# A change to a kernel

A Trainium2 kernel in Tile. Each change is traced through the code before it is run; then its result is given, and at the end why.

## The inputs

From the reference program:

~~~python
D_MODEL = 1024
BATCH = 1
SEQ = 512
DEPTH = 2
RW_HEADS = 8
RW_HEAD_DIM = 64
RW_WIDTH = RW_HEADS * RW_HEAD_DIM
RW_DECAY_RANK = 64
RW_ICLR_RANK = 64
RW_GATE_RANK = 128
RW_COLS = 3 * RW_WIDTH + RW_DECAY_RANK + RW_ICLR_RANK + RW_GATE_RANK
RW_GN_EPS = 64e-5
RET_HEADS = 4
RET_QK_DIM = 64
RET_V_DIM = 128
RET_QK_WIDTH = RET_HEADS * RET_QK_DIM
RET_V_WIDTH = RET_HEADS * RET_V_DIM
RET_COLS = 2 * RET_QK_WIDTH + 2 * RET_V_WIDTH
RET_CHUNK = 128
ROPE_BASE = 10000.0
SG_GROUPS = 4
SG_CHUNK = 128
SG_WIDTH = 512
SG_GROUP_DIM = SG_WIDTH // SG_GROUPS
SG_COLS = 2 * SG_WIDTH
N_BRANCH = 3
BRANCH_WIDTH = 512
GATE_COLS = N_BRANCH * D_MODEL
IN_COLS = RW_COLS + RET_COLS + SG_COLS + GATE_COLS
D_FF = 2816
CONV_WIDTH = 3
EPS = 1e-6
kernel_name = "hybrid_rwkv7_retention_sgu_gated_merge"
~~~

The reference program's inputs, by name, type and shape:

~~~text
x: float32 [1, 512, 1024]
norm1_g: float32 [2, 1024]
w_in: float32 [2, 1024, 7424]
rw_mu: float32 [2, 1792]
rw_w0: float32 [2, 512]
rw_w_up: float32 [2, 64, 512]
rw_a0: float32 [2, 512]
rw_a_up: float32 [2, 64, 512]
rw_g_up: float32 [2, 128, 512]
rw_k_k: float32 [2, 512]
rw_k_a: float32 [2, 512]
rw_r_k: float32 [2, 8, 64]
rw_lnx_g: float32 [2, 8, 64]
rw_lnx_b: float32 [2, 8, 64]
sg_ln_g: float32 [2, 512]
sg_ln_b: float32 [2, 512]
sg_w_s: float32 [2, 4, 128, 128]
sg_b: float32 [2, 4, 128]
w_branch: float32 [2, 3, 512, 1024]
w_out: float32 [2, 1024, 1024]
norm2_g: float32 [2, 1024]
ffn_w_up: float32 [2, 1024, 5632]
ffn_conv_w: float32 [2, 3, 5632]
ffn_conv_b: float32 [2, 5632]
ffn_w_down: float32 [2, 2816, 1024]
final_g: float32 [1024]
~~~

## The kernel

This version passes the check below.

~~~python
import math
from contextlib import ExitStack
import numpy as np
import concourse.bass as bass
from concourse import mybir
F32 = mybir.dt.float32
F32R = mybir.dt.float32r
AF = mybir.ActivationFunctionType
ALU = mybir.AluOpType
AX = mybir.AxisListType
ADD, SUB, MUL, POW, MAX = ALU.add, ALU.subtract, ALU.mult, ALU.pow, ALU.max
L = 2
D = 1024
S = 512
NC = 4
NFF = 22
DFF = 2816
RWC, RETC, SGC = 1792, 1536, 1024
NU, NR, NFP = 33, 16, 39
FILL = (10, 2, 1)
EXP_HALF = math.exp(-0.5)
PC = {}
_o = 0
for _n, _w in (("n1", 8), ("mu", 14), ("kk", 4), ("ka", 4), ("a0", 4), ("w0", 4), ("rk", 4), ("lg", 4), ("lb", 4),
               ("n2", 8), ("cw0", 44), ("cw1", 44), ("cw2", 44), ("cb", 44), ("fg", 8)):
    PC[_n] = _o
    _o += _w
NPC = _o
CC = {}
_o = 0
for _n, _w in (("ident", 128), ("gmask", 128), ("le", 128), ("bones", 128), ("ones", 1), ("bones2", 2), ("rmask", 512), ("kdec", 4), ("rdec", 2), ("mhalf", 32)):
    CC[_n] = _o
    _o += _w
NCC = _o
class Emit:
    def __init__(self, ctx, tc, a):
        self.tc, self.nc, self.a = tc, tc.nc, a
        tp = lambda n, b, **k: ctx.enter_context(tc.tile_pool(name=n, bufs=b, **k))
        self.cp = tp("cp", 1)
        self.wp = tp("wp", 2)
        self.up = tp("up", NU)
        self.rg = tp("rg", NR)
        self.sp = tp("sp", 2)
        self.pa = tp("pa", 2, space=bass.MemoryType.PSUM)
        self.ps = tp("ps", 5, space=bass.MemoryType.PSUM)
        self.pf = tp("pf", 1, space=bass.MemoryType.PSUM)
        self.dp = tp("dp", 1, space=bass.MemoryType.DRAM)
        self.cnt = 0
    def nm(self, s):
        self.cnt += 1
        return f"{s}_{self.cnt}"
    def u(self, shape=(128, 512), dt=F32, n="u"):
        return self.up.tile(list(shape), dt, name=self.nm(n), tag="u")
    def acc(self, shape=(128, 512)):
        return self.pa.tile(list(shape), F32, name=self.nm("acc"), tag="acc")
    def sm(self, shape=(128, 512)):
        return self.ps.tile(list(shape), F32, name=self.nm("sm"), tag="sm")
    def fs(self, shape=(128, 512)):
        return self.pf.tile(list(shape), F32, name=self.nm("fs"), tag="fs")
    def small(self, shape, n="s", bufs=None):
        kw = {} if bufs is None else {"bufs": bufs}
        return self.sp.tile(list(shape), F32, name=self.nm(n), tag=n, **kw)
    def rw(self, shape, n, bufs):
        return self.rwp.tile(list(shape), F32, name=self.nm(n), tag=n, bufs=bufs)
    def r(self, shape=(128, 512), dt=F32, n="r"):
        return self.rg.tile(list(shape), dt, name=self.nm(n), tag="r")
    def wunit(self, src, n=512):
        nc = self.nc
        raw = self.wp.tile([128, 512], F32, name=self.nm("wr"), tag="wr", bufs=3)
        hi = self.wp.tile([128, 512], F32R, name=self.nm("wh"), tag="wh")
        lo = self.wp.tile([128, 512], F32R, name=self.nm("wl"), tag="wl")
        with self.tc.high_priority():
            nc.sync.dma_start(raw[:, :n], src)
            nc.scalar.copy(hi[:, :n], raw[:, :n])
            nc.vector.tensor_tensor(lo[:, :n], raw[:, :n], hi[:, :n], op=SUB)
        return hi, lo
    def split(self, src, al=None):
        al = al or self.u
        hi, lo = al(dt=F32R, n="hi"), al(dt=F32R, n="lo")
        self.nc.scalar.copy(hi, src)
        self.nc.vector.tensor_tensor(lo, src, hi, op=SUB)
        return hi, lo
    def mm3(self, ps, w, x, start, stop):
        (wh, wl), (xh, xl) = w, x
        mm = self.nc.tensor.matmul
        mm(ps, wh, xl, start=start, stop=False)
        mm(ps, wh, xh, start=False, stop=False)
        mm(ps, wl, xh, start=False, stop=stop)
    def matF(self, ps, src, xs):
        for _ in self.matFg(ps, src, xs):
            pass
    def matFg(self, ps, src, xs):
        K = len(xs)
        for k0 in range(0, K, 4):
            nk = min(4, K - k0)
            hi, lo = self.wunit(src[:, k0 * 128:(k0 + nk) * 128], nk * 128)
            for j in range(nk):
                k = k0 + j
                sl = slice(j * 128, j * 128 + 128)
                self.mm3(ps, (hi[:, sl], lo[:, sl]), xs[k], k == 0, k == K - 1)
            yield
    def colF(self, l, idx):
        ps = self.acc()
        self.matF(ps, self.a["wall"][l, idx], self.h)
        return ps
    def blkT(self, l, idx):
        nc = self.nc
        pss = [self.acc((128, 2, 256)), self.acc((128, 2, 256))]
        for q in range(4):
            wh, wl = self.wunit(self.a["wall"][l, idx + q // 2][:, (q % 2) * 512:(q % 2) * 512 + 512])
            for b in range(2):
                for j in range(2):
                    k = 2 * q + j
                    xh, xl = self.h[k]
                    ws = slice(j * 256, j * 256 + 256)
                    for e in range(2):
                        o = pss[b][:, e, :]
                        ts = slice((2 * b + e) * 128, (2 * b + e) * 128 + 128)
                        nc.tensor.matmul(o, xl[:, ts], wh[:, ws], start=k == 0 and e == 0, stop=False, skip_group_check=True)
                        nc.tensor.matmul(o, xh[:, ts], wh[:, ws], start=False, stop=False, skip_group_check=True)
                        nc.tensor.matmul(o, xh[:, ts], wl[:, ws], start=False, stop=k == 7, skip_group_check=True)
            yield
        return pss
    def norm_add(self, st, xj, gname=None):
        nc, V = self.nc, self.nc.vector
        j = len(st["z"])
        if gname is not None:
            g = self.p(gname, j)
            hi, lo = self.u(dt=F32R, n="hi"), self.u(dt=F32R, n="lo")
            nc.scalar.activation(hi, xj, AF.Copy, scale=g)
            V.scalar_tensor_tensor(lo, xj, g, hi, op0=MUL, op1=SUB)
            st["z"].append((hi, lo))
        else:
            st["z"].append(None)
        sq = self.u(n="sq")
        nc.scalar.activation(sq, xj, AF.Square)
        if st["acc"] is not None:
            V.tensor_tensor(sq, st["acc"], sq, op=ADD)
        st["acc"] = sq
    def norm_new(self):
        return {"z": [], "acc": None}
    def norm_end(self, st):
        nc, V = self.nc, self.nc.vector
        pt = self.sm((128, 4))
        for c in range(NC):
            nc.tensor.matmul(pt[:, c:c + 1], st["acc"][:, c * 128:c * 128 + 128], self.c("ones")[:, 0:1], start=True, stop=True)
        ms = self.small((128, 4), "ms")
        V.tensor_scalar(ms, pt, 1.0 / D, 1e-6, op0=MUL, op1=ADD)
        rs = self.small((128, 4), "rs")
        nc.gpsimd.tensor_tensor(rs, ms, self.c("mhalf")[:, 0:4], op=POW)
        pb = self.sm()
        for c in range(NC):
            nc.tensor.transpose(pb[:, c * 128:c * 128 + 128], rs[:, c:c + 1].to_broadcast([128, 128]), self.c("ident"))
        rb = self.small((128, 512), "rsF", bufs=1)
        nc.scalar.copy(rb, pb)
        self.rsT, self.rsF = rs, rb
        self.h = st["z"]
    def c(self, n):
        i = list(CC).index(n)
        end = list(CC.values())[i + 1] if i + 1 < len(CC) else NCC
        return self.con[:, CC[n]:end]
    def p(self, n, j):
        return self.pc[:, PC[n] + j:PC[n] + j + 1]
    def run(self):
        nc, tc, a, V = self.nc, self.tc, self.a, self.nc.vector
        self.con = self.cp.tile([128, NCC], F32, name="con")
        self.load_pc(0)
        st = self.norm_new()
        xs = [self.u(n="x") for _ in range(8)]
        with tc.high_priority():
            for j in range(8):
                (nc.gpsimd if j % 2 else nc.sync).dma_start(xs[j], a["xT"][:, j, :])
        for j in range(8):
            self.norm_add(st, xs[j], "n1")
        nc.scalar.dma_start(self.con, a["con"])
        self.rst = self.cp.tile([128, 512], F32, name="rst")
        self.bonesR = self.cp.tile([128, 128], F32R, name="bonesR")
        xd = [a["xT"][:, j, :] for j in range(8)]
        for l in range(L):
            self.norm_end(st)
            mg = self.mixer(l)
            st = self.norm_new()
            x = self.wout(l, mg, xd, st)
            self.norm_end(st)
            act = self.ffn_up(l)
            st = self.norm_new()
            x, xd = self.ffn_down(l, act, x, st)
            if l == L - 1:
                self.finish(l, act, x, st["acc"])
            self.rp.__exit__(None, None, None)
    def load_pc(self, l):
        self.pc = self.sp.tile([128, NPC], F32, name=self.nm("pc"), tag="pc")
        with self.tc.high_priority():
            self.nc.scalar.dma_start(self.pc, self.a["pcols"][l])
    def mixer(self, l):
        with self.tc.tile_pool(name=f"rw{l}", bufs=1) as rp:
            self.rwp = rp
            self.filler = self.fillers(l)
            st = self.rwkv(l)
        self.rp = self.tc.tile_pool(name=f"ff{l}", bufs=NFP)
        self.fp = self.rp.__enter__()
        yrw = self.rwkv_out(l, *st)
        for _ in self.filler:
            pass
        mg = self.merge(l, 1, self.yret, None)
        mg = self.merge(l, 2, self.ysg, mg)
        th = self.gate(l, 0)
        return self.merge(l, 0, yrw, mg, th)
    def fillers(self, l):
        yield from self.retention(l)
        yield from self.sgu(l)
    def fill(self, n):
        for _ in range(n):
            next(self.filler, None)
    def f(self, shape=(128, 512), dt=F32, n="a"):
        return self.fp.tile(list(shape), dt, name=self.nm(n), tag="a")
    def rwkv(self, l):
        nc, V, A, a = self.nc, self.nc.vector, self.nc.scalar, self.a
        T, P = nc.tensor, nc.gpsimd
        q8 = lambda t: t.rearrange("p (c t) -> p c t", t=64)
        pcol = lambda n, w: self.pc[:, PC[n]:PC[n] + w]
        omu = self.small((128, 14), "omu")
        V.tensor_scalar(omu, pcol("mu", 14), -1.0, 1.0, op0=MUL, op1=ADD)
        haw = self.small((128, 8), "haw")
        V.tensor_scalar(haw, pcol("a0", 8), 0.5, None, op0=MUL)
        hka = self.small((128, 4), "hka")
        V.tensor_scalar(hka, pcol("ka", 4), 0.5, None, op0=MUL)
        oka = self.small((128, 4), "oka")
        V.tensor_scalar(oka, pcol("ka", 4), -0.5, 1.0, op0=MUL, op1=ADD)
        nkk = self.small((128, 4), "nkk")
        V.tensor_scalar(nkk, pcol("kk", 4), -0.5, None, op0=MUL)
        n2 = self.small((128, 32), "n2")
        wua = self.u(n="wua")
        nc.scalar.dma_start(wua, a["wua"][l])
        Wh, Wl = self.split(wua)
        def col(m):
            ps = self.colF(l, m)
            p = self.r(n="rwp")
            V.tensor_tensor(p, ps, self.rsF, op=MUL)
            t = self.r(n="rwc")
            A.activation(t, p, AF.Identity, scale=omu[:, m:m + 1])
            V.scalar_tensor_tensor(t[:, 1:], p[:, :511], self.p("mu", m), t[:, 1:], op0=MUL, op1=ADD)
            return t
        wa = col(12)
        A.activation(wa[0:64, :], wa[0:64, :], AF.Tanh)
        Xh, Xl = self.split(wa)
        GB = self.rwp.tile([128, 32, 128], F32, name=self.nm("GB"))
        F = self.rwp.tile([128, 4, 8], F32, name=self.nm("F"))
        ub = self.rwp.tile([128, 4, 2, 64], F32, name=self.nm("UB"))
        nc.gpsimd.memset(ub, 0.0)
        hv = [slice(0, 64), slice(64, 128)]
        AG, BK, Vf, bv = [], [], [], []
        kc, rc = [], []
        def cols3(m):
            kc.append(col(4 + m))
            rc.append(col(m))
            Vf.append(col(8 + m))
        def prep(m):
            k, r, v = kc[m], rc[m], Vf[m]
            ms = slice(m * 128, m * 128 + 128)
            pL, pA = self.sm(), self.sm()
            for i in range(3):
                w, x = (Wh, Wh, Wl)[i], (Xl, Xh, Xh)[i]
                for ks, o in ((slice(64, 128), pA), (slice(0, 64), pL)):
                    T.matmul(o, w[ks, ms], x[ks, :], start=i == 0, stop=i == 2)
            ag = self.rw((128, 2, 8, 128), "ag", 4)
            bk = self.rw((128, 8, 2, 64), "bk", 4)
            t1, t2, t3 = [self.rw((128, 2, 512), "cs", 3) for _ in range(3)]
            ld, cm = t1[:, 0, :], t1[:, 1, :]
            ci, tha = t2[:, 0, :], t2[:, 1, :]
            kkn = t3[:, 0, :]
            A.activation(kkn, k, AF.Square, scale=self.p("kk", m))
            pn = self.sm((128, 8))
            for c in range(8):
                for h in range(2):
                    T.matmul(pn[hv[h], c:c + 1], kkn[:, c * 64:c * 64 + 64], self.c("bones2")[:, h:h + 1], start=True, stop=True, skip_group_check=True)
            nm = n2[:, 8 * m:8 * m + 8]
            V.tensor_scalar(nm, pn, 1e-24, None, op0=MAX)
            V.reciprocal(nm, nm)
            A.activation(ld, pL, AF.Tanh, scale=0.5, bias=haw[:, 4 + m:5 + m])
            V.tensor_scalar(ld, ld, -0.5 * EXP_HALF, -0.5 * EXP_HALF, op0=MUL, op1=ADD)
            V.tensor_tensor_scan(ci, self.rst, ld, 0.0, op0=MUL, op1=ADD)
            V.tensor_tensor(q8(cm), q8(ci), q8(ci)[:, :, 31:32].to_broadcast([128, 8, 64]), op=SUB)
            V.tensor_tensor(ld, cm, ld, op=SUB)
            Eout, Ein, Eex = ci, cm, ld
            A.activation(Eout, cm, AF.Exp, scale=-1.0)
            A.activation(Eex, ld, AF.Exp)
            A.activation(Ein, cm, AF.Exp)
            f = F[:, m, 0:7]
            V.reciprocal(f, Eex[:, 64:512:64])
            V.tensor_tensor(f, f, Ein[:, 63:511:64], op=MUL)
            A.activation(tha, pA, AF.Tanh, scale=0.5, bias=haw[:, m:m + 1])
            for h in range(2):
                P.tensor_tensor(ag[hv[h], h, :, 64:128], q8(r)[hv[h]], q8(Ein)[hv[h]], op=MUL)
            for h in range(2):
                V.scalar_tensor_tensor(ag[hv[h], h, :, 0:64], q8(k)[hv[h]], self.p("kk", m)[hv[h]], q8(Eex)[hv[h]], op0=MUL, op1=MUL)
            V.scalar_tensor_tensor(kkn, tha, 1.0, k, op0=ADD, op1=MUL)
            A.activation(tha, tha, AF.Identity, scale=hka[:, m:m + 1], bias=oka[:, m:m + 1])
            for h in range(2):
                V.scalar_tensor_tensor(bk[hv[h], :, h, :], q8(kkn)[hv[h]], nkk[hv[h], m:m + 1], q8(Eout)[hv[h]], op0=MUL, op1=MUL)
            kp = k
            V.tensor_tensor(kp, k, tha, op=MUL)
            for h in range(2):
                V.tensor_tensor(bk[hv[h], :, 1 - h, :], q8(kp)[hv[h]], q8(Eout)[hv[h]], op=MUL)
            gm = self.c("gmask").unsqueeze(1).to_broadcast([128, 4, 128])
            for g in range(2):
                pgs = [self.sm((128, 4, 128)) for _ in range(2)]
                for j in range(4):
                    c = 4 * g + j
                    for h in range(2):
                        T.matmul(pgs[h][:, j, :], bk[hv[h], c, :, :].rearrange("p a t -> p (a t)"), ag[hv[h], h, c, :], start=True, stop=True)
                for h in range(2):
                    o = 1 - h
                    V.tensor_tensor(GB[hv[h], 8 * m + 4 * g:8 * m + 4 * g + 4, :], pgs[h][hv[h]], gm[hv[h]], op=MUL)
                    d = ag[hv[o], h, 4 * g:4 * g + 4, :]
                    A.copy(d, pgs[h][hv[o]])
                    P.tensor_tensor(d, d, gm[hv[o]], op=MUL)
            d = bk[:, 0:7].rearrange("p c a t -> p c (a t)")
            P.tensor_tensor(d, d, f.unsqueeze(2).to_broadcast([128, 7, 128]), op=MUL)
            V.scalar_tensor_tensor(kp, r, self.p("rk", m), kp, op0=MUL, op1=MUL)
            kh, kl = self.split(kp, self.r)
            pbn = self.sm()
            T.matmul(pbn, self.bonesR, kl, start=True, stop=False)
            T.matmul(pbn, self.bonesR, kh, start=False, stop=True)
            V.tensor_tensor(kp, v, pbn, op=MUL)
            AG.append(ag); BK.append(bk); bv.append(kp)
        if l == 0:
            V.memset(self.rst, 1.0)
            V.memset(self.rst[:, 0:512:64], 0.0)
            A.copy(self.bonesR, self.c("bones"))
        cols3(0)
        cols3(1)
        prep(0)
        cols3(2)
        prep(1)
        cols3(3)
        prep(2)
        gd = col(13)
        prep(3)
        A.activation(gd, gd, AF.Tanh, scale=0.5)
        V.tensor_scalar(gd, gd, 0.5, 0.5, op0=MUL, op1=ADD)
        self.solve(GB, n2)
        W, yT = [None] * 8, []
        fS = None
        def vpair(c):
            pv = self.sm((128, 4, 128))
            for m in range(4):
                T.transpose(pv[:, m, :], Vf[m][:, c * 64:c * 64 + 128], self.c("ident"))
            wp = self.rw((128, 2, 4, 2, 64), "cs", 3)
            for i in range(2):
                W[c + i] = wp[:, i]
                for h in range(2):
                    A.copy(W[c + i][hv[1 - h], :, h, :], pv[hv[i], :, 64 * h:64 * h + 64])
        vpair(0)
        for h in range(2):
            P.memset(W[0][hv[h], :, h, :], 0.0)
        for c in range(8):
            if c % 2 == 0:
                y = self.r(n="y")
            elif c < 7:
                vpair(c + 1)
            w = W[c]
            if c < 7:
                pb = self.sm((128, 4, 128))
                for m in range(4):
                    T.transpose(pb[:, m, :], BK[m][:, c, :, :].rearrange("p a t -> p (a t)"), self.c("ident"))
                if c % 2 == 0:
                    bts = self.rw((128, 2, 4, 128), "cs", 3)
                bt = bts[:, c % 2]
                A.copy(bt, pb)
            self.fill(FILL[2])
            px, py = self.sm((128, 4, 64)), self.sm((128, 4, 64))
            for o, i in ((px, 0), (py, 64)):
                for m in range(4):
                    for h in range(2):
                        T.matmul(o[hv[h], m, :], AG[m][:, h, c, i:i + 64], w[:, m, h, :], start=m == 0, stop=i == 0, skip_group_check=True)
            A.copy(ub[hv[0], :, 0, :], px[hv[0]])
            V.tensor_copy(ub[hv[1], :, 1, :], px[hv[1]])
            self.fill(FILL[2])
            pu = self.sm((128, 2, 4, 64))
            for m in range(4):
                for h in range(2):
                    T.matmul(pu[hv[h], 0, m, :], GB[:, 8 * m + c, 0:64], ub[:, m, h, :], start=m == 0, stop=True, skip_group_check=True)
            A.copy(w[hv[0], :, 0, :], pu[hv[0], 0])
            V.tensor_copy(w[hv[1], :, 1, :], pu[hv[1], 0])
            for h in range(2):
                P.tensor_copy(ub[hv[h], :, h, :], w[hv[h], :, h, :])
            self.fill(FILL[2])
            if c < 7:
                for m in range(4):
                    for h in range(2):
                        T.matmul(pu[hv[h], 1, m, :], bt[:, m, hv[h]], w[:, m, h, :], start=False, stop=True, skip_group_check=True)
                wn = W[c + 1]
                for h in range(2):
                    d = wn[hv[h], :, h, :]
                    if c == 0:
                        V.tensor_copy(d, pu[hv[h], 1])
                    else:
                        V.tensor_tensor(d, pu[hv[h], 1], fS[hv[h]], op=ADD)
                if c < 6:
                    fS = self.rw((128, 4, 64), "fS", 2)
                    for h in range(2):
                        P.tensor_tensor(fS[hv[h]], wn[hv[h], :, h, :], F[hv[h], :, c + 1:c + 2].to_broadcast([64, 4, 64]), op=MUL)
            for m in range(4):
                for h in range(2):
                    T.matmul(py[hv[h], m, :], GB[:, 8 * m + c, 64:128], ub[:, m, h, :], start=False, stop=True, skip_group_check=True)
            yr = hv[c % 2]
            for h in range(2):
                A.copy(y[yr].rearrange("p (m h d) -> p m h d", h=2, d=64)[:, :, h, :], py[hv[h]])
            if c % 2 == 0:
                continue
            h8 = lambda t: t.rearrange("p (h d) -> p h d", d=64)
            s1 = self.small((128, 8), "s1")
            V.tensor_reduce(s1, h8(y), axis=AX.X, op=ADD)
            V.tensor_scalar(s1, s1, 1.0 / 64, None, op0=MUL)
            V.tensor_tensor(h8(y), h8(y), s1.unsqueeze(2).to_broadcast([128, 8, 64]), op=SUB)
            sq = self.r(n="ysq")
            A.activation(sq, y, AF.Square)
            s2 = self.small((128, 8), "s2")
            V.tensor_reduce(s2, h8(sq), axis=AX.X, op=ADD)
            V.tensor_scalar(s2, s2, 1.0 / 64, 64e-5, op0=MUL, op1=ADD)
            rs = self.small((128, 8), "rs8")
            nc.gpsimd.tensor_tensor(rs, s2, self.c("mhalf")[:, 0:8], op=POW)
            V.tensor_tensor(h8(y), h8(y), rs.unsqueeze(2).to_broadcast([128, 8, 64]), op=MUL)
            yT.append(y)
        return yT, bv, gd
    def rwkv_out(self, l, yT, bv, gd):
        nc, V, A, T, a = self.nc, self.nc.vector, self.nc.scalar, self.nc.tensor, self.a
        gup = self.f()
        nc.scalar.dma_start(gup, a["gup"][l])
        gw, gx = self.split(gup, self.f), self.split(gd, self.f)
        out = []
        for m in range(4):
            ms = slice(m * 128, m * 128 + 128)
            pt = self.sm()
            for c in range(NC):
                T.transpose(pt[:, c * 128:c * 128 + 128], yT[c][:, ms], self.c("ident"))
            t = self.f(n="yF")
            A.activation(t, pt, AF.Identity, scale=self.p("lg", m), bias=self.p("lb", m))
            V.tensor_tensor(t, t, bv[m], op=ADD)
            pg = self.sm()
            self.mm3(pg, (gw[0][:, ms], gw[1][:, ms]), gx, True, True)
            V.tensor_tensor(t, t, pg, op=MUL)
            out.append(self.split(t, self.f))
        return out
    def solve(self, G, n2):
        V, A, T = self.nc.vector, self.nc.scalar, self.nc.tensor
        flat = lambda t: t.rearrange("p t s -> p (t s)")
        NS = self.rw((128, 32, 32), "cs", 3)
        TS = self.rw((128, 32, 32), "cs", 3)
        TMP = self.rwp.tile([128, 288], F32, name=self.nm("TMP"))
        V.memset(TS, 0.0)
        V.memset(flat(TS)[:, 0:1024:33], 1.0)
        grp = [(b, h, slice(64 * b + 32 * h, 64 * b + 32 * h + 32), slice(64 * h + 32 * b, 64 * h + 32 * b + 32)) for b in range(2) for h in range(2)]
        blk = lambda b, R: G[R, :, 32 * b:32 * b + 32].rearrange("p u t -> p t u")
        for b, h, P, R in grp:
            V.transpose(NS[P, :, :], blk(b, R))
        nu = TMP[:, 256:288]
        for b, h, P, R in grp:
            V.transpose(nu[P, :], n2[R, :])
        V.tensor_tensor(NS, NS, nu.unsqueeze(1).to_broadcast([128, 32, 32]), op=MUL)
        for k in range(31):
            r, c = 31 - k, k + 1
            tmp = TMP[:, :r * c].rearrange("p (r c) -> p r c", c=c)
            V.tensor_tensor(tmp, NS[:, k + 1:, k:k + 1].to_broadcast([128, r, c]),
                            TS[:, k:k + 1, :c].to_broadcast([128, r, c]), op=MUL)
            V.tensor_tensor(TS[:, k + 1:, :c], TS[:, k + 1:, :c], tmp, op=ADD)
        V.tensor_tensor(TS, TS, nu.unsqueeze(2).to_broadcast([128, 32, 32]), op=MUL)
        TD = self.rw((128, 32, 32), "cs", 3)
        for h in range(2):
            V.transpose(TD[64 * h:64 * h + 32].rearrange("p u s -> p s u"), TS[32 * h:32 * h + 32].rearrange("p t s -> p s t"))
        for b, h, P, R in grp:
            V.transpose(blk(b, R), TS[P, :, :])
        lo = [slice(64 * h, 64 * h + 32) for h in range(2)]
        hi = [slice(64 * h + 32, 64 * h + 64) for h in range(2)]
        self.fill(FILL[0])
        for g in range(2):
            self.fill(FILL[1])
            us = range(16 * g, 16 * g + 16)
            zs = self.r((128, 16, 32), n="zs")
            z = [self.sm((128, 16, 32)) for _ in range(2)]
            for i, u in enumerate(us):
                for h in range(2):
                    T.matmul(z[h][hi[h], i, :], G[lo[h], u, 32:64], TD[lo[h], u, :], start=True, stop=True)
            for h in range(2):
                A.copy(zs[hi[h]], z[h][hi[h]])
            pt = [self.sm((128, 16, 32)) for _ in range(2)]
            for i, u in enumerate(us):
                for h in range(2):
                    T.matmul(pt[h][lo[h], i, :], zs[hi[h], i, :], G[hi[h], u, 32:64], start=True, stop=True)
            for h in range(2):
                A.copy(G[lo[h], 16 * g:16 * g + 16, 32:64], pt[h][lo[h]])
    def retention(self, l):
        nc, V, A, T, a = self.nc, self.nc.vector, self.nc.scalar, self.nc.tensor, self.a
        ident, rsT = self.c("ident"), self.rsT
        qkF = []
        kd = []
        for blk in range(2):
            pss = yield from self.blkT(l, 14 + 2 * blk)
            tabC, tabS = self.u((128, 4, 128)), self.u((128, 4, 128))
            nc.scalar.dma_start(tabC, a["rot"][:, 2 * blk])
            nc.scalar.dma_start(tabS, a["rot"][:, 2 * blk + 1])
            ro = []
            for hf in range(2):
                s = self.u((128, 2, 256), n="qs")
                for e in range(2):
                    A.activation(s[:, e, :], pss[hf][:, e, :], AF.Identity, scale=rsT[:, 2 * hf + e:2 * hf + e + 1])
                src = s.rearrange("p c (h e d) -> p (c h) e d", e=2, d=32)
                Cc = tabC[:, 2 * hf:2 * hf + 2, :].rearrange("p c (h d) -> p (c h) d", d=32)
                Ss = tabS[:, 2 * hf:2 * hf + 2, :].rearrange("p c (h d) -> p (c h) d", d=32)
                o = self.u((128, 2, 256), n="ro")
                ov = o.rearrange("p c (h e d) -> p (c h) e d", e=2, d=32)
                b = self.u((128, 8, 2, 32), n="rb_")
                V.tensor_tensor(ov, src, Cc.unsqueeze(2).to_broadcast([128, 8, 2, 32]), op=MUL)
                V.tensor_tensor(b[:, :, 0, :], src[:, :, 1, :], Ss, op=MUL)
                V.tensor_tensor(b[:, :, 1, :], src[:, :, 0, :], Ss, op=MUL)
                V.tensor_tensor(ov[:, :, 0, :], ov[:, :, 0, :], b[:, :, 0, :], op=SUB)
                V.tensor_tensor(ov[:, :, 1, :], ov[:, :, 1, :], b[:, :, 1, :], op=ADD)
                ro.append(o)
                if blk == 1:
                    kk = self.u((128, 2, 256), n="kd")
                    V.tensor_tensor(kk.rearrange("p c (h d) -> p c h d", d=64), o.rearrange("p c (h d) -> p c h d", d=64),
                                    self.c("kdec").unsqueeze(1).unsqueeze(3).to_broadcast([128, 2, 4, 64]), op=MUL)
                    kd.append(kk)
            fs = []
            for j in range(2):
                pt = self.fs()
                for c in range(NC):
                    T.transpose(pt[:, c * 128:c * 128 + 128], ro[c // 2][:, c % 2, j * 128:j * 128 + 128], ident)
                t = self.u(n="qkF")
                A.copy(t, pt)
                fs.append(t)
            qkF.append(fs)
        qF, kF = qkF
        vt = []
        for b in range(2):
            pss = yield from self.blkT(l, 18 + 2 * b)
            row = []
            for hf in range(2):
                t = self.u((128, 2, 256), n="vt")
                for e in range(2):
                    A.activation(t[:, e, :], pss[hf][:, e, :], AF.Identity, scale=rsT[:, 2 * hf + e:2 * hf + e + 1])
                row.append(t)
            vt.append(row)
        vget = lambda h, c: vt[h % 2][c // 2][:, c % 2, (h // 2) * 128:(h // 2) * 128 + 128]
        yg = []
        for b in range(2):
            pss = yield from self.blkT(l, 22 + 2 * b)
            row = []
            for hf in range(2):
                g = self.u((128, 2, 256), n="sgg")
                for e in range(2):
                    A.activation(g[:, e, :], pss[hf][:, e, :], AF.Identity, scale=rsT[:, 2 * hf + e:2 * hf + e + 1])
                th = self.u((128, 2, 256), n="sth")
                A.activation(th, g, AF.Tanh, scale=0.5)
                V.scalar_tensor_tensor(g, th, 1.0, g, op0=ADD, op1=MUL)
                row.append(g)
            yg.append(row)
        R = None
        for c in range(NC):
            cs = slice(c * 128, c * 128 + 128)
            scs = []
            for e in range(2):
                pS = self.fs((128, 2, 128))
                ks = slice(64 * e, 64 * e + 64)
                for j in range(2):
                    T.matmul(pS[:, j, :], kF[j][ks, cs], qF[j][ks, cs], start=True, stop=True)
                sc = self.u((128, 2, 128), n="sc")
                V.tensor_tensor(sc, pS, self.c("rmask")[:, 256 * e:256 * e + 256].rearrange("p (h i) -> p h i", i=128), op=MUL)
                scs.append(sc)
            for e in range(2):
                pO = self.fs((128, 2, 128))
                ks = slice(64 * e, 64 * e + 64)
                for j in range(2):
                    T.matmul(pO[:, j, :], scs[e][:, j, :], vget(2 * j + e, c), start=True, stop=c == 0)
                    if c > 0:
                        T.matmul(pO[:, j, :], qF[j][ks, cs], R[ks, j, :], start=False, stop=True)
                y = self.u((128, 2, 128), n="ry")
                A.copy(y, pO)
                sq = self.u((128, 2, 128), n="rsq")
                A.activation(sq, y, AF.Square)
                ss = self.small((128, 2), "rss")
                V.tensor_reduce(ss, sq, axis=AX.X, op=ADD)
                V.tensor_scalar(ss, ss, 4.0 / 128, 4e-6, op0=MUL, op1=ADD)
                rr = self.small((128, 2), "rrr")
                nc.gpsimd.tensor_tensor(rr, ss, self.c("mhalf")[:, 0:2], op=POW)
                for j in range(2):
                    o = yg[e][c // 2][:, c % 2, j * 128:j * 128 + 128]
                    V.scalar_tensor_tensor(o, y[:, j, :], rr[:, j:j + 1], o, op0=MUL, op1=MUL)
            if c < NC - 1:
                pk = self.fs((128, 2, 128))
                for h in range(4):
                    hs = slice(64 * (h % 2), 64 * (h % 2) + 64)
                    T.matmul(pk[hs, h // 2, :], kd[c // 2][:, c % 2, h * 64:h * 64 + 64], vget(h, c), start=True, stop=True)
                Rn = self.small((128, 2, 128), "R")
                if c == 0:
                    V.tensor_copy(Rn, pk)
                else:
                    for j in range(2):
                        V.scalar_tensor_tensor(Rn[:, j, :], R[:, j, :], self.c("rdec")[:, j:j + 1], pk[:, j, :], op0=MUL, op1=ADD)
                R = Rn
            yield
        out = []
        for h in range(4):
            pt = self.fs()
            for c in range(NC):
                T.transpose(pt[:, c * 128:c * 128 + 128], yg[h % 2][c // 2][:, c % 2, (h // 2) * 128:(h // 2) * 128 + 128], ident)
            out.append(self.split(pt))
        self.yret = out
    def sgu(self, l):
        nc, V, A, T, a = self.nc, self.nc.vector, self.nc.scalar, self.nc.tensor, self.a
        vg = [self.u(n="sgv") for _ in range(NC)]
        for b in range(2):
            pss = yield from self.blkT(l, 30 + 2 * b)
            for c in range(NC):
                A.activation(vg[c][:, b * 256:b * 256 + 256], pss[c // 2][:, c % 2, :], AF.Gelu, scale=self.rsT[:, c:c + 1])
        lg, lb = self.u(), self.u()
        nc.scalar.dma_start(lg, a["sglg"][l:l + 1, :].to_broadcast([128, 512]))
        nc.scalar.dma_start(lb, a["sglb"][l:l + 1, :].to_broadcast([128, 512]))
        for c in range(NC):
            st = self.small((128, 6), "bst")
            V.bn_stats(st, vg[c])
            mv = self.small((128, 2), "bmv")
            V.bn_aggr(mv, st)
            ve = self.small((128, 1), "bve")
            V.tensor_scalar(ve, mv[:, 1:2], 1e-6, None, op0=ADD)
            rs = self.small((128, 1), "brs")
            nc.gpsimd.tensor_tensor(rs, ve, self.c("mhalf")[:, 0:1], op=POW)
            V.tensor_scalar(vg[c], vg[c], mv[:, 0:1], rs[:, 0:1], op0=SUB, op1=MUL)
            V.tensor_tensor(vg[c], vg[c], lg, op=MUL)
            V.tensor_tensor(vg[c], vg[c], lb, op=ADD)
        bs = self.u((128, 4, 128))
        nc.scalar.dma_start(bs.rearrange("p g i -> p (g i)"), a["sgb"][l:l + 1, :].to_broadcast([128, 512]))
        ws = self.u((128, 4, 128))
        nc.scalar.dma_start(ws, a["sgw"][l])
        V.tensor_tensor(ws, ws, self.c("le").unsqueeze(1).to_broadcast([128, 4, 128]), op=MUL)
        out = []
        for g in range(4):
            pu = self.acc()
            yield from self.matFg(pu, self.a["wall"][l, 26 + g], self.h)
            ug = self.u(n="sgu")
            V.tensor_tensor(ug, pu, self.rsF, op=MUL)
            A.activation(ug, ug, AF.Gelu)
            pm = self.fs((128, 4, 128))
            for c in range(NC):
                T.matmul(pm[:, c, :], vg[c][:, g * 128:g * 128 + 128], ws[:, g, :], start=True, stop=True)
            t = self.u((128, 4, 128), n="sgm")
            V.tensor_tensor(t, pm, bs[:, g, :].unsqueeze(1).to_broadcast([128, 4, 128]), op=ADD)
            t2 = t.rearrange("p c i -> p (c i)")
            V.tensor_tensor(t2, t2, ug, op=MUL)
            out.append(self.split(t2, self.r))
        self.ysg = out
    def gate(self, l, br):
        out = []
        for m in range(8):
            pg = self.colF(l, 34 + br * 8 + m)
            t = self.u(n="gth")
            self.nc.vector.tensor_tensor(t, pg, self.rsF, op=MUL)
            self.nc.scalar.activation(t, t, AF.Tanh, scale=0.5)
            out.append(t)
        return out
    def merge(self, l, br, y, mg, th=None):
        nc, V = self.nc, self.nc.vector
        out = []
        for m in range(8):
            if th is None:
                pg = self.colF(l, 34 + br * 8 + m)
                t = self.f(n="gth")
                V.tensor_tensor(t, pg, self.rsF, op=MUL)
                nc.scalar.activation(t, t, AF.Tanh, scale=0.5)
            else:
                t = th[m]
            ps = self.acc()
            self.matF(ps, self.a["wall"][l, 58 + br * 4 + m // 2][:, (m % 2) * 512:(m % 2) * 512 + 512], y)
            V.scalar_tensor_tensor(t, t, 1.0, ps, op0=ADD, op1=MUL)
            if mg is not None:
                V.tensor_tensor(mg[m], mg[m], t, op=ADD)
                t = mg[m]
            out.append(t if th is None else self.split(t, self.f))
        return out
    def wout(self, l, mg, xd, st):
        nc, V = self.nc, self.nc.vector
        out = []
        for m in range(8):
            xi = self.u(n="xi")
            nc.sync.dma_start(xi, xd[m])
            ps = self.acc()
            self.matF(ps, self.a["wall"][l, 70 + m], mg)
            V.scalar_tensor_tensor(xi, ps, 0.5, xi, op0=MUL, op1=ADD)
            out.append(xi)
            self.norm_add(st, xi, "n2")
        return out
    def ffn_up(self, l):
        nc, V, A = self.nc, self.nc.vector, self.nc.scalar
        nt = [0]
        def at():
            nt[0] += 1
            return (self.f if nt[0] <= NFP else self.r)(dt=F32R, n="ah")
        act = []
        for i in range(NFF):
            cs = []
            for j in (i, NFF + i):
                ps = self.acc()
                self.matF(ps, self.a["wall"][l, 78 + 2 * i + (j >= NFF)], self.h)
                u = self.u(n="fu")
                V.tensor_tensor(u, ps, self.rsF, op=MUL)
                t = self.u(n="cv")
                A.activation(t, u, AF.Identity, scale=self.p("cw2", j), bias=self.p("cb", j))
                V.scalar_tensor_tensor(t[:, 1:], u[:, :511], self.p("cw1", j), t[:, 1:], op0=MUL, op1=ADD)
                V.scalar_tensor_tensor(t[:, 2:], u[:, :510], self.p("cw0", j), t[:, 2:], op0=MUL, op1=ADD)
                cs.append(t)
            g, v = cs
            th = self.u(n="fth")
            A.activation(th, g, AF.Tanh, scale=0.5)
            V.scalar_tensor_tensor(th, th, 1.0, g, op0=ADD, op1=MUL)
            V.tensor_tensor(th, th, v, op=MUL)
            hi, lo = at(), at()
            A.copy(hi, th)
            V.tensor_tensor(lo, th, hi, op=SUB)
            act.append((hi, lo))
        return act
    def ffn_down(self, l, act, x, st):
        nc, V = self.nc, self.nc.vector
        if l < L - 1:
            self.load_pc(l + 1)
        xd = []
        for m in range(8):
            if l == L - 1 and m == 7:
                break
            ps = self.acc()
            self.matF(ps, self.a["wdn"][l, m], act)
            V.scalar_tensor_tensor(x[m], ps, 0.5, x[m], op0=MUL, op1=ADD)
            self.norm_add(st, x[m], "n1" if l < L - 1 else None)
            if l < L - 1:
                d = self.dp.tile([128, 512], F32, name=self.nm("xd"))
                nc.gpsimd.dma_start(d, x[m])
                xd.append(d)
        return x, xd
    def finish(self, l, act, x, acc):
        nc, V, A, T = self.nc, self.nc.vector, self.nc.scalar, self.nc.tensor
        ps = self.acc()
        self.matF(ps, self.a["wdn"][l, 7], act)
        V.scalar_tensor_tensor(x[7], ps, 0.5, x[7], op0=MUL, op1=ADD)
        sq = self.u(n="sq")
        A.activation(sq, x[7], AF.Square)
        pt = self.sm((128, 4))
        for i, s in enumerate((acc, sq)):
            for c in range(NC):
                T.matmul(pt[:, c:c + 1], s[:, 128 * c:128 * c + 128], self.c("ones"), start=i == c == 0, stop=i == 1, skip_group_check=True)
        ms, rs = self.small((128, 4), "ms"), self.small((128, 4), "rs")
        V.tensor_scalar(ms, pt, 1.0 / D, 1e-6, op0=MUL, op1=ADD)
        nc.gpsimd.tensor_tensor(rs, ms, self.c("mhalf")[:, 0:4], op=POW)
        pb = self.sm()
        for c in range(NC):
            T.transpose(pb[:, 128 * c:128 * c + 128], rs[:, c:c + 1].to_broadcast([128, 128]), self.c("ident"))
        for j in range(8):
            t = self.u(n="o")
            V.scalar_tensor_tensor(t, x[j], self.p("fg", j), pb, op0=MUL, op1=MUL)
            (nc.sync if j % 2 else nc.scalar).dma_start(self.a["out"][:, j, :], t)
_INV_FREQ = [float.fromhex(s) for s in (
    "0x1.0000000000000p+0 0x1.7c65c60000000p-1 0x1.1a9f260000000p-1 0x1.a3f4960000000p-2 "
    "0x1.3803020000000p-2 0x1.cfa0800000000p-3 0x1.5875480000000p-3 0x1.ffd7080000000p-4 "
    "0x1.7c47540000000p-4 0x1.1a88860000000p-4 0x1.a3d2fc0000000p-5 0x1.37ea0a0000000p-5 "
    "0x1.cf7b660000000p-6 0x1.5859b60000000p-6 0x1.ffae120000000p-7 0x1.7c28e60000000p-7 "
    "0x1.1a71ec0000000p-7 0x1.a3b1680000000p-8 0x1.37d1120000000p-8 0x1.cf56460000000p-9 "
    "0x1.583e260000000p-9 0x1.ff85260000000p-10 0x1.7c0a780000000p-10 0x1.1a5b4a0000000p-10 "
    "0x1.a38fca0000000p-11 0x1.37b8240000000p-11 0x1.cf31380000000p-12 0x1.5822940000000p-12 "
    "0x1.ff5c2c0000000p-13 0x1.7bec160000000p-13 0x1.1a44b60000000p-13 0x1.a36e2e0000000p-14").split()]
def _constants():
    i = np.arange(128)
    con = {}
    con["ident"] = np.eye(128)
    lt = (i[:, None] < i[None, :]).astype(np.float64)
    le = (i[:, None] <= i[None, :]).astype(np.float64)
    con["le"] = le
    con["gmask"] = np.tile(np.concatenate([lt[:64, :64], le[:64, :64]], 1), (2, 1))
    con["bones"] = ((i[:, None] // 64) == (i[None, :] // 64)).astype(np.float64)
    con["ones"] = np.ones((128, 1))
    con["bones2"] = ((i[:, None] // 64) == np.arange(2)[None]).astype(np.float64)
    lg = np.log(1.0 - 2.0 ** (-5.0 - np.arange(4))).astype(np.float32).astype(np.float64)
    rm = le[:, None, :] * np.exp(-(i[:, None, None] + 1.0) * lg[None, :, None]) * 0.125
    con["rmask"] = rm[:, [0, 2, 1, 3]].reshape(128, 512)
    con["kdec"] = np.exp((127.0 - i[:, None]) * lg[None]) * 0.125
    con["rdec"] = np.exp(128.0 * lg)[2 * np.arange(2)[None] + i[:, None] // 64]
    con["mhalf"] = np.full((128, 32), -0.5)
    c = np.concatenate([con[n] for n in CC], 1).astype(np.float32)
    ang = np.arange(S, dtype=np.float32)[:, None] * np.asarray(_INV_FREQ, np.float32)[None]
    cs = np.stack([np.cos(ang.astype(np.float64)), np.sin(ang.astype(np.float64))], 0)
    qd = np.exp((np.arange(S) % 128 + 1.0)[:, None] * lg[None])
    q = cs[:, :, None, :] * qd[None, :, :, None]
    k = np.repeat(cs[:, :, None, :], 4, 2)
    rot = np.concatenate([q, k], 0).reshape(4, 4, 128, 128).transpose(2, 0, 1, 3)
    return c, np.ascontiguousarray(rot).astype(np.float32)
def _chunks(w):
    K, N = w.shape
    return w.reshape(K // 128, 128, N // 128, 128).transpose(2, 1, 0, 3).reshape(N // 128, 128, K)
def _tblock(w):
    return w.reshape(2, 4, 128, 256).transpose(0, 2, 1, 3).reshape(2, 128, 1024)
def _cols(v):
    return v.reshape(-1, 128).T
def _layout(i):
    wall, wdn, pcols = [], [], []
    for l in range(L):
        w = i["w_in"][l]
        b = RWC + RETC
        gate0 = b + SGC
        parts = [_chunks(w[:, :RWC])]
        for j in range(2):
            parts.append(_tblock(w[:, RWC + 256 * j:RWC + 256 * j + 256]))
        for j in range(2):
            wv = w[:, RWC + 512 + 512 * j:RWC + 1024 + 512 * j].reshape(D, 4, 128)
            for e in range(2):
                parts.append(_tblock(wv[:, [e, e + 2]].reshape(D, 256)))
        parts.append(_chunks(w[:, b:b + 512]))
        for j in range(2):
            parts.append(_tblock(w[:, b + 512 + 256 * j:b + 768 + 256 * j]))
        parts.append(_chunks(w[:, gate0:]))
        for j in range(3):
            parts.append(_chunks(i["w_branch"][l, j]).reshape(4, 2, 128, 512).transpose(0, 2, 1, 3).reshape(4, 128, 1024))
        parts.append(_chunks(i["w_out"][l]))
        parts.append(_chunks(i["ffn_w_up"][l]).reshape(2, NFF, 128, 1024).transpose(1, 0, 2, 3).reshape(2 * NFF, 128, 1024))
        wall.append(np.concatenate(parts, 0))
        wdn.append(_chunks(i["ffn_w_down"][l]))
        c = {"n1": i["norm1_g"][l], "mu": i["rw_mu"][l], "kk": i["rw_k_k"][l], "ka": i["rw_k_a"][l], "a0": i["rw_a0"][l], "w0": i["rw_w0"][l],
             "rk": i["rw_r_k"][l], "lg": i["rw_lnx_g"][l], "lb": i["rw_lnx_b"][l], "n2": i["norm2_g"][l],
             "cw0": i["ffn_conv_w"][l, 0], "cw1": i["ffn_conv_w"][l, 1], "cw2": i["ffn_conv_w"][l, 2],
             "cb": i["ffn_conv_b"][l], "fg": i["final_g"]}
        pcols.append(np.concatenate([_cols(c[n]) for n in PC], 1))
    con, rot = _constants()
    return {
        "xT": i["x"][0].T.reshape(8, 128, S).transpose(1, 0, 2),
        "con": con, "rot": rot,
        "wall": np.stack(wall), "wdn": np.stack(wdn), "pcols": np.stack(pcols),
        "wua": np.concatenate([i["rw_w_up"], i["rw_a_up"]], 1), "gup": i["rw_g_up"],
        "sglg": i["sg_ln_g"], "sglb": i["sg_ln_b"],
        "sgb": i["sg_b"].reshape(L, 512),
        "sgw": i["sg_w_s"].transpose(0, 3, 1, 2),
    }
def kernel(**inputs):
    import concourse.bacc as _bacc
    import concourse.tile as _tile
    from concourse.bass_utils import run_bass_kernel_spmd as _run
    arrays = {n: np.ascontiguousarray(v) for n, v in _layout({n: np.asarray(v) for n, v in inputs.items()}).items()}
    nc = _bacc.Bacc("TRN2", target_bir_lowering=False, num_devices=1)
    args = {n: nc.dram_tensor(n, v.shape, F32, kind="ExternalInput").ap() for n, v in arrays.items()}
    args["out"] = nc.dram_tensor("out", (128, 8, S), F32, kind="ExternalOutput").ap()
    with _tile.TileContext(nc, schedule_with_timeline_sim=True) as tc, ExitStack() as ctx:
        Emit(ctx, tc, args).run()
    r = _run(nc, [arrays], core_ids=[0])
    y = r.results[0]["out"]
    return np.ascontiguousarray(y.transpose(1, 0, 2).reshape(D, S).T)[None]
~~~

## The check

Each version is built for the chip and then run in the instruction-level simulator with its race detector on. The run must end, and the outputs must be finite and agree with the reference within bounds. A version can fail by a data race, a semaphore race, a deadlock, NaN or inf, wrong values, a read of memory that it has not written, or a refusal by the build. The simulator fills memory that was never written with NaN and refuses most reads of bytes that still belong to an earlier tile. Tile gives a tile its slot at its first write; tiles of one tag take their slots in the order in which the code first writes them, while other ready work may be reordered; a deadlock over slots is found when the kernel is built.

## Change 1, to the kernel above

~~~diff
--- before.py
+++ after.py
@@ -17,7 +17,7 @@
 DFF = 2816
 RWC, RETC, SGC = 1792, 1536, 1024
 NU, NR, NFP = 33, 16, 39
-FILL = (10, 2, 1)
+FILL = (12, 2, 2)
 EXP_HALF = math.exp(-0.5)
 PC = {}
 _o = 0
@@ -209,6 +209,17 @@
     def fillers(self, l):
         yield from self.retention(l)
         yield from self.sgu(l)
+        self.gd = {}
+        for br in (1, 2):
+            for m in range(8):
+                pg = self.acc()
+                yield from self.matFg(pg, self.a["wall"][l, 34 + br * 8 + m], self.h)
+                t = self.u(n="gth")
+                self.nc.vector.tensor_tensor(t, pg, self.rsF, op=MUL)
+                self.nc.scalar.activation(t, t, AF.Tanh, scale=0.5)
+                d = self.dp.tile([128, 512], F32, name=self.nm("gd"))
+                self.nc.scalar.dma_start(d, t)
+                self.gd[br, m] = d
     def fill(self, n):
         for _ in range(n):
             next(self.filler, None)
@@ -266,7 +277,8 @@
             ag = self.rw((128, 2, 8, 128), "ag", 4)
             bk = self.rw((128, 8, 2, 64), "bk", 4)
             t1, t2, t3 = [self.rw((128, 2, 512), "cs", 3) for _ in range(3)]
-            ld, cm = t1[:, 0, :], t1[:, 1, :]
+            ld = t1[:, 0, :]
+            cx = t1.rearrange("p a t -> p (a t)")[:, 504:1024].rearrange("p (c t) -> p c t", t=65)
             ci, tha = t2[:, 0, :], t2[:, 1, :]
             kkn = t3[:, 0, :]
             A.activation(kkn, k, AF.Square, scale=self.p("kk", m))
@@ -280,20 +292,20 @@
             A.activation(ld, pL, AF.Tanh, scale=0.5, bias=haw[:, 4 + m:5 + m])
             V.tensor_scalar(ld, ld, -0.5 * EXP_HALF, -0.5 * EXP_HALF, op0=MUL, op1=ADD)
             V.tensor_tensor_scan(ci, self.rst, ld, 0.0, op0=MUL, op1=ADD)
-            V.tensor_tensor(q8(cm), q8(ci), q8(ci)[:, :, 31:32].to_broadcast([128, 8, 64]), op=SUB)
-            V.tensor_tensor(ld, cm, ld, op=SUB)
-            Eout, Ein, Eex = ci, cm, ld
-            A.activation(Eout, cm, AF.Exp, scale=-1.0)
-            A.activation(Eex, ld, AF.Exp)
-            A.activation(Ein, cm, AF.Exp)
+            V.tensor_tensor(cx[:, :, 1:65], q8(ci), q8(ci)[:, :, 31:32].to_broadcast([128, 8, 64]), op=SUB)
+            V.tensor_scalar(cx[:, :, 0:1], q8(ci)[:, :, 31:32], -1.0, None, op0=MUL)
+            Eout = ci
+            A.activation(q8(Eout), cx[:, :, 1:65], AF.Exp, scale=-1.0)
+            A.activation(cx, cx, AF.Exp)
+            Ein, Eex = cx[:, :, 1:65], cx[:, :, 0:64]
             f = F[:, m, 0:7]
-            V.reciprocal(f, Eex[:, 64:512:64])
-            V.tensor_tensor(f, f, Ein[:, 63:511:64], op=MUL)
+            V.reciprocal(f, cx[:, 1:8, 0])
+            V.tensor_tensor(f, f, cx[:, 0:7, 64], op=MUL)
             A.activation(tha, pA, AF.Tanh, scale=0.5, bias=haw[:, m:m + 1])
             for h in range(2):
-                P.tensor_tensor(ag[hv[h], h, :, 64:128], q8(r)[hv[h]], q8(Ein)[hv[h]], op=MUL)
+                V.tensor_tensor(ag[hv[h], h, :, 64:128], q8(r)[hv[h]], Ein[hv[h]], op=MUL)
             for h in range(2):
-                V.scalar_tensor_tensor(ag[hv[h], h, :, 0:64], q8(k)[hv[h]], self.p("kk", m)[hv[h]], q8(Eex)[hv[h]], op0=MUL, op1=MUL)
+                V.scalar_tensor_tensor(ag[hv[h], h, :, 0:64], q8(k)[hv[h]], self.p("kk", m)[hv[h]], Eex[hv[h]], op0=MUL, op1=MUL)
             V.scalar_tensor_tensor(kkn, tha, 1.0, k, op0=ADD, op1=MUL)
             A.activation(tha, tha, AF.Identity, scale=hka[:, m:m + 1], bias=oka[:, m:m + 1])
             for h in range(2):
@@ -302,7 +314,7 @@
             V.tensor_tensor(kp, k, tha, op=MUL)
             for h in range(2):
                 V.tensor_tensor(bk[hv[h], :, 1 - h, :], q8(kp)[hv[h]], q8(Eout)[hv[h]], op=MUL)
-            gm = self.c("gmask").unsqueeze(1).to_broadcast([128, 4, 128])
+            causal = lambda t: P.affine_select(t, t, [[0, 8], [1, 2], [1, 64]], ALU.is_ge, 0.0, base=-1, channel_multiplier=-1)
             for g in range(2):
                 pgs = [self.sm((128, 4, 128)) for _ in range(2)]
                 for j in range(4):
@@ -311,10 +323,11 @@
                         T.matmul(pgs[h][:, j, :], bk[hv[h], c, :, :].rearrange("p a t -> p (a t)"), ag[hv[h], h, c, :], start=True, stop=True)
                 for h in range(2):
                     o = 1 - h
-                    V.tensor_tensor(GB[hv[h], 8 * m + 4 * g:8 * m + 4 * g + 4, :], pgs[h][hv[h]], gm[hv[h]], op=MUL)
-                    d = ag[hv[o], h, 4 * g:4 * g + 4, :]
-                    A.copy(d, pgs[h][hv[o]])
-                    P.tensor_tensor(d, d, gm[hv[o]], op=MUL)
+                    A.copy(GB[hv[h], 8 * m + 4 * g:8 * m + 4 * g + 4, :], pgs[h][hv[h]])
+                    A.copy(ag[hv[o], h, 4 * g:4 * g + 4, :], pgs[h][hv[o]])
+            for h in range(2):
+                causal(GB[hv[h], 8 * m:8 * m + 8, :].rearrange("p c (a t) -> p c a t", a=2))
+                causal(ag[hv[1 - h], h].rearrange("p c (a t) -> p c a t", a=2))
             d = bk[:, 0:7].rearrange("p c a t -> p c (a t)")
             P.tensor_tensor(d, d, f.unsqueeze(2).to_broadcast([128, 7, 128]), op=MUL)
             V.scalar_tensor_tensor(kp, r, self.p("rk", m), kp, op0=MUL, op1=MUL)
@@ -446,18 +459,25 @@
     def solve(self, G, n2):
         V, A, T = self.nc.vector, self.nc.scalar, self.nc.tensor
         flat = lambda t: t.rearrange("p t s -> p (t s)")
+        grp = [slice(32 * i, 32 * i + 32) for i in range(4)]
+        def diag(d):
+            for i, R in enumerate(grp):
+                g = G[R, :, 32 * (i % 2):32 * (i % 2) + 32]
+                o, s = (d[R], g) if d is GD else (g, d[R])
+                if i < 2:
+                    A.copy(o, s)
+                else:
+                    self.nc.gpsimd.tensor_copy(o, s)
+        GD = self.rw((128, 32, 32), "cs", 3)
+        diag(GD)
         NS = self.rw((128, 32, 32), "cs", 3)
         TS = self.rw((128, 32, 32), "cs", 3)
         TMP = self.rwp.tile([128, 288], F32, name=self.nm("TMP"))
         V.memset(TS, 0.0)
         V.memset(flat(TS)[:, 0:1024:33], 1.0)
-        grp = [(b, h, slice(64 * b + 32 * h, 64 * b + 32 * h + 32), slice(64 * h + 32 * b, 64 * h + 32 * b + 32)) for b in range(2) for h in range(2)]
-        blk = lambda b, R: G[R, :, 32 * b:32 * b + 32].rearrange("p u t -> p t u")
-        for b, h, P, R in grp:
-            V.transpose(NS[P, :, :], blk(b, R))
+        V.transpose(NS, GD.rearrange("p u t -> p t u"))
         nu = TMP[:, 256:288]
-        for b, h, P, R in grp:
-            V.transpose(nu[P, :], n2[R, :])
+        V.transpose(nu, n2)
         V.tensor_tensor(NS, NS, nu.unsqueeze(1).to_broadcast([128, 32, 32]), op=MUL)
         for k in range(31):
             r, c = 31 - k, k + 1
@@ -467,10 +487,10 @@
             V.tensor_tensor(TS[:, k + 1:, :c], TS[:, k + 1:, :c], tmp, op=ADD)
         V.tensor_tensor(TS, TS, nu.unsqueeze(2).to_broadcast([128, 32, 32]), op=MUL)
         TD = self.rw((128, 32, 32), "cs", 3)
-        for h in range(2):
-            V.transpose(TD[64 * h:64 * h + 32].rearrange("p u s -> p s u"), TS[32 * h:32 * h + 32].rearrange("p t s -> p s t"))
-        for b, h, P, R in grp:
-            V.transpose(blk(b, R), TS[P, :, :])
+        V.transpose(TD.rearrange("p u s -> p s u"), TS.rearrange("p t s -> p s t"))
+        TT = self.rw((128, 32, 32), "cs", 3)
+        V.transpose(TT.rearrange("p u t -> p t u"), TS)
+        diag(TT)
         lo = [slice(64 * h, 64 * h + 32) for h in range(2)]
         hi = [slice(64 * h + 32, 64 * h + 64) for h in range(2)]
         self.fill(FILL[0])
@@ -487,7 +507,7 @@
             pt = [self.sm((128, 16, 32)) for _ in range(2)]
             for i, u in enumerate(us):
                 for h in range(2):
-                    T.matmul(pt[h][lo[h], i, :], zs[hi[h], i, :], G[hi[h], u, 32:64], start=True, stop=True)
+                    T.matmul(pt[h][lo[h], i, :], zs[hi[h], i, :], TT[hi[h], u, :], start=True, stop=True)
             for h in range(2):
                 A.copy(G[lo[h], 16 * g:16 * g + 16, 32:64], pt[h][lo[h]])
     def retention(self, l):
@@ -664,10 +684,8 @@
         out = []
         for m in range(8):
             if th is None:
-                pg = self.colF(l, 34 + br * 8 + m)
                 t = self.f(n="gth")
-                V.tensor_tensor(t, pg, self.rsF, op=MUL)
-                nc.scalar.activation(t, t, AF.Tanh, scale=0.5)
+                nc.gpsimd.dma_start(t, self.gd[br, m])
             else:
                 t = th[m]
             ps = self.acc()
~~~

### Trace

1. Hunks in order.
 - `FILL` goes from (10,2,1) to (12,2,2).
 - `fillers` appends 16 gate columns (tag `acc`, tag `u`, a DRAM tile each, `self.gd`).
 - `prep` replaces `cm` by `cx`, a 65-wide view in `t1`. `f`, `Ein` and `Eex` come from it, and one product moves from GpSimd to Vector.
 - The `gmask` products become copies plus `affine_select` on `GB` and `ag`.
 - `solve` adds `GD` and `TT` (tag `cs`, 3 slots), uses full 128-partition transposes, and lets `pt` read `TT`.
 - `merge` loads its gate from DRAM.

2. `cx` bounds. Flat 504:1024 holds 520 = 8*65 elements, inside 1024. It overlaps `ld` (0:512) at 504..511. Is `ld` read after `cx` is written? Its last reader is `V.tensor_tensor_scan(ci, self.rst, ld, ...)`, which comes before. The later `Eex` is `cx[:, :, 0:64]`, so the overlap does no damage.

3. `cx` values. Column t+1 holds ci[t]-ci[31] and column 0 holds -ci[31]. The exclusive exponent at t is ci[t-1]-ci[31], which is column t; at t=0 it is -ci[31]. `f` takes the reciprocal of column 0 of chunks 1..7 times column 64 of chunks 0..6, which are the old indices 64,128,.. and 63,127,... Both shapes are [128,7]. All 65 columns are written before the in-place Exp, and `Eout` reads `cx` ahead of it.

4. Mask. The test is -1 - p + a + t >= 0. For a=0 it gives t>p; for a=1 it gives t>=p, the `lt` and `le` halves. For `hv[1]` this needs p counted from the operand's first partition. The Trainium skill does not say how the channel index is counted, so this stays open. Both operands are in SBUF, as GpSimd needs.

5. Solve. Group i covers partitions 32i..32i+31 and column block i%2; the old R=64h+32b with block b is i=2h+b. `V.transpose(nu, n2)` gives nu[32i+u, t] = n2[32i+t, u], matching `NS[32i+u, t, s]`. `TD` at 64h comes from `TS` at 64h, the b=0 group now held there. `diag(TT)` writes only cols 0:32 at `lo` and cols 32:64 at `hi`, so `G[lo, u, 32:64]`, read by the z matmuls, survives until the last copy. `TT[hi[h], u, :]` equals the old `G[hi, u, 32:64]`. `d is GD` resolves at call time, after `GD` is bound.

6. Tag `cs`: GD, NS, TS fill three slots. TD takes GD's (last read is the NS transpose or the GD copy's reader) and TT takes NS's after the elimination. The first `wp` takes TS's and `bts` takes TD's after the z matmuls. The next `wp`, at c=1, takes TT's after the pt matmuls. There is no cycle here.

7. Filler schedule. `blkT` yields 4 times. Retention: 6*4 = 24, plus 4 chunk yields = 28. Sgu: 2*4 = 8, giving 36; then `matFg` with K=8 yields twice per g, at 37-38, 39-40, 41-42, 43-44. The body after `yield from self.matFg` of group g, ending in `out.append(self.split(t2, self.r))`, runs on calls 39, 41, 43, 45.
 Old calls inside `rwkv`: 10+2*2+8*3 = 38, so none of those splits ran there.
 New calls: 12+2*2 = 16 in `solve`, then 6 per chunk. c=3 makes calls 35..40 and c=4 makes 41..46. Call 39 falls in c=3; calls 41, 43, 45 fall in c=4. All eight `ysg` tiles of tag `r` are now first written, in code order, before the end of chunk 4.

8. Can 16 `r` slots carry that? Holders after `prep`: `bv` (4, since `kp = k` is the column tile), `gd` (1), `Vf` (4). Through c=3 add y0 and y1: 11. Split g=0 gives 13, and `ysq` at c=3 comes and goes. Split g=1 gives 15. Split g=2's hi is 16 and its lo needs a 17th. `Vf` frees when `vpair(6)` transposes it. That work needs only an `sm` slot and depends on no `r` tile, so it may be scheduled ahead. This point is survivable: 12 without `Vf`, then lo, hi, lo = 15, and y2 = 16.

9. Next in tag order is `sq = self.r(n="ysq")` at c=5. Held: bv 4, gd 1, y0..y2 3, ysg 8 = 16. Could `gd` leave? It is read by `self.split(gd, self.f)` in `rwkv_out`, whose destination pool reuses the space of the `rw` pool. The recurrence of c=6 and c=7 does not need y, and there are five `sm` slots, so in principle that split might be reached early. Granting it, `ysq` gets the slot and returns it, and y3 (c=6) takes it: 4+4+8 = 16 again.

10. Then `ysq` at c=7 needs a slot. Who can release one?
 - y0..y3: read by the transposes in `rwkv_out`. Each m reads `yT[c][:, ms]` for all four c, including y3, and y3 is final only after `sq`, `s2` and `rs`, all from this `ysq`.
 - `bv[m]`: read by `V.tensor_tensor(t, t, bv[m], op=ADD)`, whose `t` comes from those transposes.
 - `ysg`: read only in `merge(l, 2, ...)`. Its matmuls need `acc` tiles behind those of `merge(l, 1, ...)`. With two `acc` slots, those wait for `scalar_tensor_tensor` on `t = self.f(n="gth")`. In tag `a` that `t` comes after the `yF` tiles, whose first write again needs y3.
 Every holder waits for `ysq` and `ysq` waits for a holder. Reordering cannot place `ysq` before `ysg`, since first writes within one tag follow the code.

11. The old version at the same place: bv 4, gd 1, y 4 and one `ysq` is 10, and the splits came later, after the `ysq` tiles had gone. Its eight tiles then bring bv 4 + y 4 + 8 = 16 with `gd` released by its split, so 16 slots sufficed exactly.

12. Remaining places. Gate tiles use `acc` between yields while the recurrence uses only `sm`, so they do not interleave badly. `self.gd` is complete before `merge`, because `for _ in self.filler` drains the last 76-64 = 12 yields. The DRAM tiles carry unique names like the eight live `xd` tiles. Scale, tanh and column index 34+br*8+m match the removed code.

13. Weighing. The certain fault is the slot cycle on tag `r` in layer 0, found while the kernel is scheduled. The mask's partition origin is only an open question and would be met later. The forecast is a deadlock over slots.

Verdict before the run: it deadlocks (chance of passing: 4 in 100).

### Result

The version deadlocked.

~~~text
DeadlockException: Deadlock detected!
Tile sm_725_4041 (needed by I-4042, InstMatmult from kernel.py::86) is waiting for a slot of tag 'sm' of pool 'ps' (bufs=5); all of that tag's slots are held by sm_713_3999, sm_715_4007, sm_718_4016, sm_720_4024, sm_723_4033.
Tile ysq_705_3977 (needed by I-3978, InstActivation from kernel.py::431) is waiting for a slot of tag 'r' of pool 'rg' (bufs=16); all of that tag's slots are held by hi_546_3111, hi_566_3206, hi_580_3278, hi_593_3343, lo_547_3112, lo_567_3207, lo_581_3279, lo_594_3344, rwc_139_635, rwc_181_857, rwc_70_287, rwc_97_413, y_341_1996, y_459_2605, y_560_3187, y_641_3617.
Tile acc_800_4370 (needed by I-4377, InstMatmult from kernel.py::86) is waiting for a slot of tag 'acc' of pool 'pa' (bufs=2); all of that tag's slots are held by acc_790_4326, acc_795_4348.
Tile wh_812_4416 (needed by I-4419, InstTensorCopy from kernel.py::74) is waiting for a slot of tag 'wh' of pool 'wp' (bufs=2); all of that tag's slots are held by wh_802_4372, wh_807_4394.
Tile wr_826_4481 (needed by I-4484, InstDMACopy from kernel.py::73) is waiting for a slot of tag 'wr' of pool 'wp' (bufs=3); all of that tag's slots are held by wr_811_4415, wr_816_4437, wr_821_4459.
If the tiles on a line above must be live at the same time, raise bufs= for their tag or give some of them another tag.
  line 865, in kernel: with _tile.TileContext(nc, schedule_with_timeline_sim=True) as tc, ExitStack() as ctx:
~~~

## Trying a fix

Step 10 found it: `ysq_705_3977` waits while `r` holds eight `hi`/`lo` halves of `ysg`, four `rwc` tiles of `bv` and four `y` tiles. One unsplit tile per group, split only after `rwkv_out`, supplies the missing slots without another buffer or fewer filler calls.

~~~diff
--- before.py
+++ after.py
@@ -203,4 +203,5 @@
         for _ in self.filler:
             pass
+        self.ysg = [self.split(t, self.r) for t in self.ysg]
         mg = self.merge(l, 1, self.yret, None)
         mg = self.merge(l, 2, self.ysg, mg)
@@ -665,9 +666,9 @@
             for c in range(NC):
                 T.matmul(pm[:, c, :], vg[c][:, g * 128:g * 128 + 128], ws[:, g, :], start=True, stop=True)
-            t = self.u((128, 4, 128), n="sgm")
+            t = self.r((128, 4, 128), n="sgm")
             V.tensor_tensor(t, pm, bs[:, g, :].unsqueeze(1).to_broadcast([128, 4, 128]), op=ADD)
             t2 = t.rearrange("p c i -> p (c i)")
             V.tensor_tensor(t2, t2, ug, op=MUL)
-            out.append(self.split(t2, self.r))
+            out.append(t2)
         self.ysg = out
     def gate(self, l, br):
~~~

At the last `ysq`, tag `r` needs at most bv 4, gd 1, y 4, sgm 4 and ysq 1, so 14 of 16. The tightest place is y2 with `Vf` still held, exactly 16, and `vpair(6)` frees `Vf` without an `r` tile. The later splits can wait for `rwkv_out`, which takes no `r` slot. Tag `u` only loses tiles. The remaining risk is a fault hidden so far, chiefly how `affine_select` counts partitions on the upper half. Chance of passing: 80 in 100.

The patched version passed the check.

The run confirms that no slot cycle is left and that the outputs agree, in the simulator; the patched version was not run on a chip. The patch cures the fault: each group holds one `r` tile instead of two during the recurrence. It gives up the overlap of the four `ysg` splits with `rwkv`, since they now stand after the filler drain.

## Why change 1 failed

The rule is that first writes of a tag follow code order, as the stated check says, so the last `ysq` cannot go ahead of tiles written before it, and one of them must be released without it. `FILL = (10, 2, 1)` had protected these lines: its 38 calls ended before the first split, so all the splits came after the last `ysq`.

On a chip. The build stops while the instructions are being ordered, so no program exists and nothing reaches a chip.

The trace in hindsight. Steps 7 to 10 decided it, and on the fault they hold, though step 10 leaves out that y0 to y2 are also kept by the full `sm` tag: the `pt` and `pg` tiles ahead leave no slot for the m=3 transposes. Step 11 overstates one point: in the old version the splits stood after `rwkv_out`, where `y` and `bv` have their last reads, so 16 was an upper bound and not a count that had to be met exactly. Step 9 granted, without proof, that `gd` could leave early; the message confirms it, since the holders include no tile for `gd`. Step 8's early release of `Vf` is confirmed likewise. Step 4 left the mask's partition origin open; the patched version leaves the mask lines unchanged, so its pass settles that for the simulator. Step 6's exact slot assignment in `cs` was inference, but no `cs` line appears in the message.

To carry over. When a fill count or generator order changes how much filler code runs inside another phase, number the yields, find which long-lived tiles of a shared tag now get their first write earlier, and at each later first write of that tag count its holders and ask whether one of them can be released without that write.
